# A change to a kernel

A Trainium2 kernel in Tile for eight cores. Each change is traced through the code before it is run; then its result is given, and at the end why.

## The inputs

From the reference program:

~~~python
D_MODEL = 1024
BATCH = 1
SEQ = 1024
DEPTH = 1
GRID_W = 64
CTX_LEN = 256
D_HYENA = D_MODEL // 2
SHORT_CONV = 3
FILTER_BANDS = 16
FILTER_EMB = 1 + 2 * FILTER_BANDS
FILTER_ORDER = 64
DECAY_TARGET = 1e-2
FAST_DECAY_PCT = 0.3
SLOW_DECAY_PCT = 1.5
HEAD_DIM = 64
D_ATTN = D_MODEL // 2
N_HEADS = D_ATTN // HEAD_DIM
N_KV_HEADS = N_HEADS // 4
GQA_GROUP = N_HEADS // N_KV_HEADS
D_KV = N_KV_HEADS * HEAD_DIM
WINDOW = 128
BLOCK = 128
NB_SIDE = WINDOW // BLOCK
KEYS_PER_BLOCK = (2 * NB_SIDE + 1) * BLOCK
ROPE_BASE = 10000.0
NEG_INF = -1e30
N_BRANCHES = 2
IN_SPLITS = (3 * D_HYENA, 3 * D_HYENA + D_ATTN, 3 * D_HYENA + D_ATTN + D_KV, 3 * D_HYENA + D_ATTN + 2 * D_KV)
IN_COLS = IN_SPLITS[-1] + N_BRANCHES * D_MODEL
N_GROUPS = 4
EXPERTS_PER_GROUP = 4
N_EXPERTS = N_GROUPS * EXPERTS_PER_GROUP
TOP_K = 2
D_EXPERT = D_MODEL // 4
LN_EPS = 1e-5
DEEPNORM_ALPHA = (2.0 * DEPTH) ** 0.25
DEEPNORM_BETA = (8.0 * DEPTH) ** -0.25
~~~

The reference program's inputs, by name, type and shape, before any split over the cores:

~~~text
x: bfloat16 [1, 1024, 1024]
c: bfloat16 [1, 1024]
ctx: bfloat16 [1, 256, 1024]
c_ctx: bfloat16 [1024]
ada_w: bfloat16 [1, 1024, 6144]
ada_b: bfloat16 [1, 6144]
w_in: bfloat16 [1, 1024, 4352]
hy_conv_w: bfloat16 [1, 3, 1, 1536]
hy_conv_b: bfloat16 [1, 1536]
hy_w1: bfloat16 [1, 33, 64]
hy_b1: bfloat16 [1, 64]
hy_w2: bfloat16 [1, 64, 64]
hy_b2: bfloat16 [1, 64]
hy_w3: bfloat16 [1, 64, 64]
hy_b3: bfloat16 [1, 64]
hy_w4: bfloat16 [1, 64, 1024]
hy_freq: bfloat16 [1, 64]
hy_bias: bfloat16 [1, 512]
attn_sinks: bfloat16 [1, 8]
w_branch_hy: bfloat16 [1, 512, 1024]
w_branch_attn: bfloat16 [1, 512, 1024]
w_out: bfloat16 [1, 1024, 1024]
ln1_g: bfloat16 [1, 1024]
ln1_b: bfloat16 [1, 1024]
w_group: bfloat16 [1, 1024, 4]
b_group: bfloat16 [1, 4]
w_router: bfloat16 [1, 1024, 16]
b_router: bfloat16 [1, 16]
w_gate_e: bfloat16 [1, 16, 1024, 256]
w_up_e: bfloat16 [1, 16, 1024, 256]
w_down_e: bfloat16 [1, 16, 256, 1024]
ln2_g: bfloat16 [1, 1024]
ln2_b: bfloat16 [1, 1024]
~~~

## The kernel

This version passes the check below. Parts that the changes do not touch are left out, as marked.

~~~python
import math
import ml_dtypes
import numpy as np
import concourse.bass as bass
from concourse import mybir
F32 = mybir.dt.float32
BF = mybir.dt.bfloat16
ACT = mybir.ActivationFunctionType
ALU = mybir.AluOpType
AX = mybir.AxisListType
GROUPS = [list(range(8))]
ALPHA = 2.0 ** 0.25
EPS = 1e-5
L = 1024
NEG = -1e30
def _tables():
    bf = ml_dtypes.bfloat16
    t = {}
    i = np.arange(L, dtype=np.float64)
    ang = np.pi * np.outer(2 * i + 1, 2 * i + 1) / 4096.0
    t["ctab"] = np.cos(ang).astype(bf)
    phi = np.pi * (i + 0.5) / 2048.0
# ... lines 23 to 38 left out
    col = np.tile(np.arange(64), 16)
    ra = np.concatenate([row[:, None] * inv, col[:, None] * inv], -1)
    ra = np.tile(np.repeat(ra.T, 2, axis=0), (2, 1))
# ... lines 42 to 52 left out
    t["cst"] = cst.astype(bf)
    cst2 = np.zeros((128, 4, 128), np.float32)
    cst2[:, 0] = np.arange(1, 129)[None]
    cst2[:, 1] = np.where(q <= k, 1.0, 0.0)
    al = np.float32(ALPHA).astype(bf).astype(np.float64)
    cst2[:, 2] = np.eye(128) * al
    cst2[:, 3] = np.eye(128) * (ALPHA - al)
    t["cst2"] = cst2.astype(bf)
    t["idf"] = np.eye(128, dtype=np.float32)
    return t
def input_shard_spec():
    a = ("core_a", "core_b", "hbm")
    return {
        "x": (None, a, None),
        "ctx": (None, a, None),
        "w_gate_e": (None, a, None, None),
        "w_up_e": (None, a, None, None),
        "w_down_e": (None, a, None, None),
    }
def kernel(tc, ins, outs):
# ... lines 73 to 75 left out
    V, S, G, PE, SY = nc.vector, nc.scalar, nc.gpsimd, nc.tensor, nc.sync
    def gather(out, in_, stream, pattern="R p f -> S p R f", **kw):
        with tc.collective(replica_groups=GROUPS, shared_outs=[out], sems=1, stream=stream) as cc:
            inc = cc.remote_dma_broadcast_einops(out, in_, remote_sem=cc.sems[0], **(kw or {"repeat": pattern}))
            cc.wait_inc(cc.sems[0], inc, acquire=[out])
    with tc.sbuf_pool(name="cpool", bufs=1) as cp, tc.sbuf_pool(name="work", bufs=2) as wp, \
            tc.psum_pool(name="ps", bufs=4) as pp, tc.tile_pool(name="dr", bufs=1, space=bass.MemoryType.DRAM) as dp:
        def sb(shape, dt=BF, name=None, tag=None):
            return cp.tile(shape, dt, name=name, tag=tag or name)
        def bank(dt=F32):
            return pp.tile([128, 512 if dt == F32 else 1024], dt, name="bank", tag="bank")
        adaw = ins["ada_w"][0].rearrange("(p k) n -> p k n", k=8)
        xs = sb([128, 1024], BF, "xs")
        S.dma_start(out=xs[:], in_=ins["x"][0])
        cs = sb([32, 1024], BF, "cs", "s2")
        S.dma_start(out=cs[:], in_=ins["ctx"][0])
# ... lines 92 to 99 left out
        S.dma_start(out=cst[:], in_=tab["cst"][:])
# ... lines 101 to 118 left out
        cols = [(wA[:, :, 0:64], pid * 64 + 1024), (wA[:, :, 64:128], pid * 64),
                (wB[:, :, 0:64], pid * 64 + 512), (wB[:, :, 64:128], kv + 2176),
                (wQ[:, :, 0:64], pid * 64 + 1536), (wQ[:, :, 64:128], kv + 2048)]
        for dst, off in cols[0:2]:
            SY.dma_start(out=dst, in_=win[:, :, bass.ds(off, 64)])
        def warm(n):
            pw = bank()
            for _ in range(n):
                PE.matmul(pw[:], ident, cst[:, 1:5, :].rearrange("p a b -> p (a b)"), start=True, stop=True)
        onesb = sb([128, 128], BF, "onesb")
        V.memset(onesb[:], 1.0)
        onef = sb([1, 128], F32, "onef")
        V.memset(onef[:], 1.0)
        mhalf = sb([128, 1], F32, "mhalf")
        V.memset(mhalf[:], -0.5)
        w1f = sb([97, 128], F32, "w1f")
        V.memset(w1f[:], 0.0)
        w2f = sb([128, 2, 128], F32, "w2f")
        V.memset(w2f[:], 0.0)
        upA = sb([128, 1026], BF, "upA", "s9")
        up1 = sb([64, 1026], BF, "up1", "s8")
        for t in (upA, up1):
            V.memset(t[:, 0:1], 0.0)
            V.memset(t[:, 1025:1026], 0.0)
        def stats(srcs, n=128):
            st = wp.tile([128, 2, 6], F32, name="bnst", tag="bnst")
            for j in range(2):
                V.bn_stats(out=st[0:n, j, :], in_=srcs[j])
            mv = wp.tile([128, 2], F32, name="bnmv", tag="bnmv")
            V.bn_aggr(out=mv[0:n], in_=st[0:n])
            rs = wp.tile([128, 1], F32, name="bnrs", tag="bnrs")
            V.tensor_scalar(out=rs[0:n], in0=mv[0:n, 1:2], scalar1=EPS, scalar2=None, op0=ALU.add)
            G.tensor_tensor(out=rs[0:n], in0=rs[0:n], in1=mhalf[0:n], op=ALU.pow)
            return mv, rs
        def halves(t, n=128):
            return [t[0:n, 0:512], t[0:n, 512:1024]]
        with tc.manual_schedule(engines={mybir.EngineType.PE, mybir.EngineType.DVE, mybir.EngineType.Activation, mybir.EngineType.SP}):
            mine = sb([128, 8, 160], BF, "mine")
            xh = sb([128, 1024], BF, "xh", "s0")
            ch = sb([32, 1024], BF, "ch", "s1")
            sc = sb([128, 8, 2], BF, "sc")
            evs = [sb([128, 8, 640], BF, f"ev{j}", f"big{j}") for j in range(2)]
            mv, rs = stats(halves(xs))
            mvc, rsc = stats(halves(cs, 32), 32)
            V.tensor_scalar(out=xh[:], in0=xs[:], scalar1=mv[:, 0:1], scalar2=rs[:], op0=ALU.subtract, op1=ALU.mult)
            V.tensor_scalar(out=ch[:], in0=cs[:], scalar1=mvc[0:32, 0:1], scalar2=rsc[0:32], op0=ALU.subtract, op1=ALU.mult)
            S.activation(sc[:], cin[:], ACT.Silu)
            pt = bank(BF)
# ... lines 167 to 171 left out
            V.tensor_copy(mine[:, 0:4, 0:128], pt[:, 0:512].rearrange("p (k t) -> p k t", k=4))
            S.copy(mine[:, 4:8, 0:128], pt[:, 512:1024].rearrange("p (k t) -> p k t", k=4))
            V.tensor_copy(mine[:, :, 128:160], pc[:, 0:256].rearrange("p (k t) -> p k t", k=8))
            for j in range(2):
                gather(evs[j][:], mine[:, 4 * j:4 * j + 4, :].rearrange("p k t -> p (k t)"), "x" if j == 0 else "y")
            cwr = sb([4, 3, 64], BF, "cwr")
            V.memset(cwr[0:1, 0, 0:1], 0.0)
            SY.dma_start(out=cwr[0:3], in_=ins["hy_conv_w"][0, :, 0, :].rearrange("t (j c) -> t j c", j=3)[:, :, bass.ds(pid * 64, 64)])
            SY.dma_start(out=cwr[3:4], in_=ins["hy_conv_b"][:].rearrange("o (j c) -> o j c", j=3)[:, :, bass.ds(pid * 64, 64)])
            for dst, off in cols[2:6]:
                SY.dma_start(out=dst, in_=win[:, :, bass.ds(off, 64)])
            decay = sb([128, 8, 64], F32, "decay", "s4")
            SY.dma_start(out=decay[:], in_=tab["decay"][:, bass.ds(pid * 64, 64)].rearrange("(k p) c -> p k c", p=128))
# ... lines 185 to 188 left out
            for h in range(2):
                SY.dma_start(out=ctab[h][:], in_=tab["ctab"][:].rearrange("(k p) n -> p k n", p=128)[:, :, 512 * h:512 * h + 512])
            rope = sb([128, 2, 1024], BF, "rope", "x1")
            SY.dma_start(out=rope[:], in_=tab["rope"][:])
            tw = sb([128, 8, 2], F32, "tw")
# ... lines 194 to 200 left out
            SY.dma_start(out=adaB[:], in_=adaw[:, :, bass.ds(pid * 512 + 2048, 512)])
            cst2 = sb([128, 4, 128], BF, "cst2")
            SY.dma_start(out=cst2[:], in_=tab["cst2"][:])
            idf = sb([128, 128], F32, "idf")
            SY.dma_start(out=idf[:], in_=tab["idf"][:])
# ... lines 206 to 210 left out
            SY.dma_start(out=brb[:, 4:20], in_=ins["b_router"][:])
            wed = sb([128, 2, 2, 1024], BF, "wed")
            for e in range(2):
                SY.dma_start(out=wed[:, e], in_=ins["w_down_e"][0, e].rearrange("(k p) n -> p k n", p=128))
            pa = bank()
            for j in range(2):
                for k in range(8):
                    PE.matmul(pa[:, 2 * j:2 * j + 2], adaA[:, k, 128 * j:128 * j + 128], sc[:, k, :], start=(k == 0), stop=False)
                PE.matmul(pa[:, 2 * j:2 * j + 2], adab[:, 128 * j:128 * j + 128], onesb[0:1, 0:2], start=False, stop=True)
            mA = sb([128, 4], F32, "mA")
            V.tensor_copy(mA[:], pa[:, 0:4])
# ... lines 222 to 230 left out
            frq = sb([128, 1], F32, "frq")
            V.tensor_scalar(out=frq[:], in0=fb[:, 0:1], scalar1=1.0 / (2 * math.pi), scalar2=None, op0=ALU.mult)
            fbb = sb([128, 3], F32, "fbb")
            V.tensor_scalar(out=fbb[:], in0=fb[:, 1:4], scalar1=frq[:], scalar2=None, op0=ALU.mult)
            def layer(l, src):
                ps = bank()
                PE.matmul(ps[:], w1f[:] if l == 0 else w2f[:, l - 1, :], src[:], start=True, stop=True)
                a = wp.tile([128, 512], F32, name="fa", tag="w2a")
                V.tensor_scalar(out=a[:], in0=ps[:], scalar1=frq[:], scalar2=fbb[:, l:l + 1], op0=ALU.mult, op1=ALU.add)
                rr = wp.tile([128, 512], F32, name="fr", tag="w2b")
                V.tensor_scalar(out=rr[:], in0=a[:], scalar1=12582912.0, scalar2=12582912.0, op0=ALU.add, op1=ALU.subtract)
                V.tensor_tensor(out=a[:], in0=a[:], in1=rr[:], op=ALU.subtract)
                hdn = wp.tile([128, 512], F32 if l < 2 else BF, name="hdn", tag="hdn")
                S.activation(hdn[:], a[:], ACT.Sin, scale=2 * math.pi)
                return hdn
# ... lines 246 to 254 left out
            def modulated(k):
                o, i_, s1, s2 = hT[:, k, :].rearrange("p (r t) -> p r t", r=8), evk[k][:, :, 0:128], mod[:, 8 + k, 0:1], mod[:, k, 0:1]
                if k % 4 == 3:
                    S.activation(o, i_, ACT.Identity, bias=s2, scale=s1)
                else:
                    V.tensor_scalar(out=o, in0=i_, scalar1=s1, scalar2=s2, op0=ALU.mult, op1=ALU.add)
# ... lines 261 to 268 left out
            def proj(w):
                ps = [bank(), bank()]
                for k in range(8):
                    for n in range(2):
                        PE.matmul(ps[n][:], w[:, k, :], hT[:, k, 512 * n:512 * n + 512], start=(k == 0), stop=(k == 7))
                return ps
            def conv(dst, up, c, n):
                t = wp.tile([128, 1024], BF, name="cv", tag="w2b")
                V.tensor_scalar(out=t[0:n], in0=up[0:n, 1:1025], scalar1=c[0:n, 1:2], scalar2=c[0:n, 3:4], op0=ALU.mult, op1=ALU.add)
                V.scalar_tensor_tensor(out=t[0:n], in0=up[0:n, 0:1024], scalar=c[0:n, 0:1], in1=t[0:n], op0=ALU.mult, op1=ALU.add)
                V.scalar_tensor_tensor(out=dst, in0=up[0:n, 2:1026], scalar=c[0:n, 2:3], in1=t[0:n], op0=ALU.mult, op1=ALU.add)
# ... lines 280 to 348 left out
            def rope_(n):
                s_ = slice(512 * n, 512 * n + 512)
                psw = bank()
                PE.matmul(psw[:], cst[:, 1, :], qk[:, s_], start=True, stop=True)
                ta = wp.tile([128, 512], BF, name="ta", tag="xa", bufs=1)
                tb = wp.tile([128, 512], BF, name="tb", tag="xb", bufs=1)
                V.tensor_tensor(out=ta[:], in0=qk[:, s_], in1=rope[:, 0, s_], op=ALU.mult)
                V.tensor_tensor(out=tb[:], in0=psw[:], in1=rope[:, 1, s_], op=ALU.mult)
                V.tensor_tensor(out=rot[:, s_], in0=ta[:], in1=tb[:], op=ALU.add)
                V.tensor_copy(kk[:, s_], rot[64:128, s_])
            tho = sb([128, 8, 256], BF, "tho", "m8a")
            open_ = {}
            def gates(t, u):
                if u == 0:
                    open_[t] = bank()
                pg = open_[t]
                for k in range(8):
                    PE.matmul(pg[:, 256 * u:256 * u + 256], hT[:, k, 128 * (t + u):128 * (t + u) + 128],
                              wG[:, k].rearrange("p j c -> p (j c)"), start=(k == 0), stop=(k == 7))
                if u == 1:
                    S.activation(tho[:, t:t + 2, :], pg[:].rearrange("p (u c) -> p u c", u=2), ACT.Tanh, scale=0.5)
# ... lines 370 to 401 left out
            modd = dp.tile([1, 4096], F32, name="modd")
# ... lines 403 to 411 left out
            def dft(h):
                fp = pp.tile([128, 4, 4, 64], F32, name="fp", tag="sp", bufs=2)
                for kc in range(4):
                    for t in range(8):
                        PE.matmul(fp[:, kc].rearrange("p a c -> p (a c)"), ctab[h][:, t, 128 * kc:128 * kc + 128],
                                  R4[:, t].rearrange("p a c -> p (a c)"), start=(t == 0), stop=(t == 7))
                return fp
            def spectrum(h, fp):
# ... lines 420 to 423 left out
                Hr = wp.tile(sh3, BF, name="Hr", tag="Hr")
                Hi = wp.tile(sh3, BF, name="Hi", tag="Hi")
                t1, t2, t3, t4 = (wp.tile(sh3, F32, name=f"t{i}", tag=f"t{i}", bufs=1) for i in range(4))
# ... lines 427 to 435 left out
                m = [wp.tile(sh3, BF, name=f"m{i}", tag=f"m{i}") for i in range(4)]
# ... lines 437 to 442 left out
            def inverse():
                py = [bank(), bank()]
                for kc in range(8):
                    for j, yy in enumerate((Yr, Yz)):
                        for n in range(2):
                            mv_ = ctab[n][:, kc, :] if j == 0 else ctab[1 - n][:, kc, ::-1]
                            PE.matmul(py[n][64 * n:64 * n + 64, :], yy[:, kc, :], mv_, start=(j == 0 and kc == 0), stop=(j == 1 and kc == 7))
                V.tensor_tensor(out=Yc[64:128, 0:4, :], in0=py[0][0:64, :].rearrange("p (a b) -> p a b", b=128),
                                in1=x0l[:].rearrange("p (a b) -> p a b", b=128), op=ALU.mult)
                V.tensor_tensor(out=Yc[64:128, 4:8, :], in0=py[1][64:128, :].rearrange("p (a b) -> p a b", b=128),
                                in1=vx0[64:128, 512:1024].rearrange("p (a b) -> p a b", b=128), op=ALU.mult)
            st = {}
            def blocks(n):
                return [n] + ([n - 1] if n > 0 else []) + ([n + 1] if n < 7 else [])
            def smm(n):
                q = rot[0:64, 128 * n:128 * n + 128]
                sp = pp.tile([128, 1024], F32, name="sp", tag="sp", bufs=2)
                PE.matmul(sp[:, 0:256], q, kc_[:], start=True, stop=True)
                for i, bl in enumerate(blocks(n)):
                    o = 256 + 128 * i
                    PE.matmul(sp[:, o:o + 128], q, kk[:, 128 * bl:128 * bl + 128], start=True, stop=(bl == n))
                    if bl != n:
                        PE.matmul(sp[:, o:o + 128], ident, cst[:, 2 if bl < n else 3, :], start=False, stop=True)
                st["s", n] = sp
            def smx(n):
                sp = st.pop(("s", n))
                nk = 256 + 128 * len(blocks(n))
                mx = wp.tile([128, 1], F32, name="mx", tag="mx")
                V.reduce_max(out=mx[:], in_=sp[:, 0:nk], axis=AX.X)
                nm = wp.tile([128, 1], F32, name="nm", tag="nm")
                V.tensor_scalar(out=nm[:], in0=mx[:], scalar1=-0.125, scalar2=nsink[:], op0=ALU.mult, op1=ALU.min)
                P = wp.tile([128, 640], BF, name="P", tag="P")
                sm = wp.tile([128, 2], F32, name="sm", tag="sm")
                S.activation(P[:, 0:nk], sp[:, 0:nk], ACT.Exp, bias=nm[:], scale=0.125, accum_out=sm[:, 0:1])
                S.activation(sm[:, 1:2], nm[:], ACT.Exp, bias=psink[:])
                st[n] = (P, sm, nk)
            def flip(n):
                P, sm, nk = st[n]
                den = wp.tile([128, 1], F32, name="den", tag="den")
                V.tensor_tensor(out=den[:], in0=sm[:, 0:1], in1=sm[:, 1:2], op=ALU.add)
                V.reciprocal(out=den[:], in_=den[:])
                Pn = wp.tile([128, 640], BF, name="Pn", tag="Pn")
                V.tensor_scalar(out=Pn[:, 0:nk], in0=P[:, 0:nk], scalar1=den[:], scalar2=None, op0=ALU.mult)
                ptp = bank(BF)
                for i in range(nk // 128):
                    PE.transpose(ptp[:, 128 * i:128 * i + 128], Pn[:, 128 * i:128 * i + 128], ident)
                PT = wp.tile([128, 640], BF, name="PT", tag="PT")
                S.copy(PT[:, 0:nk], ptp[:, 0:nk])
                st[n] = PT
            def values(n):
                PT = st.pop(n)
                if n % 4 == 0:
                    st["po"] = bank()
                po = st["po"]
                vals = [vc[:, 0, :], vc[:, 1, :]] + [va[:, bl, :] for bl in blocks(n)]
                for i, vv in enumerate(vals):
                    PE.matmul(po[0:64, 128 * (n % 4):128 * (n % 4) + 128], vv, PT[:, 128 * i:128 * i + 128], start=(i == 0), stop=(i == len(vals) - 1))
                if n % 4 == 3:
                    S.copy(Yc[0:64, n - 3:n + 1, :], po[0:64, :].rearrange("p (a b) -> p a b", b=128))
            f0 = dft(0)
            spectrum(0, f0)
# ... lines 504 to 514 left out
            wbo = sb([128, 2, 8, 1024], BF, "wbo_", "wbo")
            wb, wo = wbo[:, 0], wbo[:, 1]
            SY.dma_start(out=wb[64:128], in_=ins["w_branch_hy"][0].rearrange("(r c) n -> c r n", c=64))
            SY.dma_start(out=wb[0:64], in_=ins["w_branch_attn"][0].rearrange("(r c) n -> c r n", c=64))
            SY.dma_start(out=wo, in_=ins["w_out"][0].rearrange("(k p) n -> p k n", p=128))
            g1b, g2b = (sb([128, 1024], F32, f"bc{h}", f"tc{h}") for h in range(2))
            for t, o in ((g1b, 0), (g2b, 3072)):
# ... lines 522 to 524 left out
            SY.dma_start(out=g8[8:16], in_=ins["ln1_b"][0].rearrange("(k p) -> k p", p=128))
            s8_ = sb([16, 128], F32, "s8_")
            SY.dma_start(out=s8_[:], in_=modd[0, 1024:3072].rearrange("(k p) -> k p", p=128))
            mg = sb([128, 1024], BF, "mg", "s11")
            mgT = sb([128, 8, 128], BF, "mgT", "s12")
            r4 = lambda ap: ap.rearrange("p (a b) -> p a b", b=128)
            we = sb([128, 2, 2, 8, 256], BF, "we", "ht")
            weg, weu = we[:, 0], we[:, 1]
            for e in range(2):
                SY.dma_start(out=weg[:, e], in_=ins["w_gate_e"][0, e].rearrange("(k p) f -> p k f", p=128))
                SY.dma_start(out=weu[:, e], in_=ins["w_up_e"][0, e].rearrange("(k p) f -> p k f", p=128))
            lnp = sb([128, 4, 1024], BF, "lnp", "m8a")
            for j, n in enumerate(["ln1_g", "ln1_b", "ln2_g", "ln2_b"]):
                SY.dma_start(out=lnp[:, j, :], in_=ins[n][:].to_broadcast([128, 1024]))
            g1h = sb([128, 1024], BF, "g1h", "s9")
            g2h = sb([128, 1024], BF, "g2h", "s8")
            fill = {0: (4, 1), 1: (6, 0), 2: (6, 1)}
            for n in range(8):
                if n < 6:
                    smm(n + 2)
                flip(n)
                if n < 6:
                    smx(n + 2)
                if n == 3:
                    S.activation(g1h[:], g1b[:], ACT.Copy, scale=0.5)
                if n == 7:
                    S.copy(g2h[:], g2b[:])
                if n > 3:
                    V.tensor_tensor(out=wo[:, n - 4, :], in0=wo[:, n - 4, :], in1=g1h[:], op=ALU.mult)
                if n in fill:
                    gates(*fill[n])
# ... lines 556 to 559 left out
        gather(th[:].rearrange("p r j c -> p r (j c)"), tho[:], "y", rearrange="R p S f -> S p R f")
        Ya = sb([128, 8, 128], BF, "Ya", "s13")
        gather(Ya[:], Yc[:], "x", rearrange="R p S f -> S p R f")
        with tc.manual_schedule(engines={mybir.EngineType.PE, mybir.EngineType.DVE, mybir.EngineType.Activation}):
            lh = sb([128, 8, 3], F32, "lh")
# ... lines 565 to 569 left out
            PE.transpose(psc[:, 0:16], s8_[:], idf[0:16, 0:16])
            sT = sb([128, 16], F32, "sT")
            V.tensor_copy(sT[:, 0:8], psc[:, 0:8])
            V.tensor_scalar(out=sT[:, 8:16], in0=psc[:, 8:16], scalar1=1.0, scalar2=None, op0=ALU.add)
            wm = sb([128, 8, 20], F32, "wm")
            V.tensor_tensor(out=wm[:], in0=wr[:], in1=sT[:, 8:16].unsqueeze(2).to_broadcast([128, 8, 20]), op=ALU.mult)
            wg = sb([128, 8, 20], F32, "wg")
            V.tensor_tensor(out=wg[:], in0=wm[:], in1=lh[:, :, 0:1].to_broadcast([128, 8, 20]), op=ALU.mult)
            prw = bank()
            for k in range(8):
                PE.matmul(prw[0:3, 0:20], lh[:, k, :], wm[:, k, :], start=(k == 0), stop=(k == 7))
            prs = bank()
            for k in range(8):
                PE.matmul(prs[0:1, 0:20], sT[:, k:k + 1], wr[:, k, :], start=(k == 0), stop=(k == 7))
            rows = sb([3, 20], F32, "rows")
            V.tensor_copy(rows[:], prw[0:3, 0:20])
            V.tensor_tensor(out=br[:], in0=br[:], in1=prs[0:1, 0:20], op=ALU.add)
            pco = bank()
            for j in range(3):
                PE.matmul(pco[:, 32 * j:32 * j + 20], idf[0:3, j:j + 1].to_broadcast([3, 128]), rows[:], start=True, stop=True)
            PE.matmul(pco[:, 96:116], onef[:], br[:], start=True, stop=True)
            rcc = sb([128, 4, 20], F32, "rcc")
            V.tensor_copy(rcc[:], pco[:, 0:128].rearrange("p (a b) -> p a b", b=32)[:, :, 0:20])
            shb = sb([128, 8], BF, "shb")
            V.tensor_copy(shb[:], sT[:, 0:8])
            pbe = bank()
            for j in range(2):
                for e in range(2):
                    for f in range(2):
                        q = 4 * j + 2 * e + f
                        for k in range(8):
                            PE.matmul(pbe[:, q:q + 1], we[:, j, e, k, 128 * f:128 * f + 128], shb[:, k:k + 1], start=(k == 0), stop=(k == 7))
            ebias = sb([128, 2, 2, 2], F32, "ebias")
            V.tensor_copy(ebias[:], pbe[:, 0:8].rearrange("p (j e f) -> p j e f", j=2, e=2))
            for k in range(4, 8):
                V.tensor_tensor(out=wo[:, k, :], in0=wo[:, k, :], in1=g1h[:], op=ALU.mult)
            for k in range(8):
                if k < 5:
                    S.activation(we[:, :, :, k, :], we[:, :, :, k, :], ACT.Copy, scale=sT[:, 8 + k:9 + k])
                else:
                    V.tensor_scalar(out=we[:, :, :, k, :], in0=we[:, :, :, k, :], scalar1=sT[:, 8 + k:9 + k], scalar2=None, op0=ALU.mult)
            warm(3)
            br_ = []
            for n in range(2):
                s_ = slice(512 * n, 512 * n + 512)
                ph_, pa_ = bank(), bank()
                for r in range(8):
                    PE.matmul(ph_[:], Ya[64:128, r, :], wb[64:128, r, s_], start=(r == 0), stop=(r == 7))
                    PE.matmul(pa_[:], Ya[0:64, r, :], wb[0:64, r, s_], start=(r == 0), stop=(r == 7))
                br_.append((ph_, pa_))
            for n in range(2):
                s_ = slice(512 * n, 512 * n + 512)
                ph_, pa_ = br_[n]
                ma = wp.tile([128, 512], BF, name="ma", tag="xa", bufs=1)
                mb = wp.tile([128, 512], BF, name="mb", tag="xb", bufs=1)
                V.scalar_tensor_tensor(out=r4(ma[:]), in0=th[:, 4 * n:4 * n + 4, 0, :], scalar=1.0, in1=r4(ph_[:]), op0=ALU.add, op1=ALU.mult)
                V.scalar_tensor_tensor(out=r4(mb[:]), in0=th[:, 4 * n:4 * n + 4, 1, :], scalar=1.0, in1=r4(pa_[:]), op0=ALU.add, op1=ALU.mult)
                V.tensor_tensor(out=mg[:, s_], in0=ma[:], in1=mb[:], op=ALU.add)
            for n in range(2):
                for f in range(2):
                    V.tensor_tensor(out=wed[:, n, f, :], in0=wed[:, n, f, :], in1=g2h[:], op=ALU.mult)
            x1 = sb([128, 1024], F32, "x1", "x1")
            pxo = pp.tile([128, 2, 512], F32, name="pxo", tag="sp", bufs=2)
            for m in range(2):
                for j in range(2):
                    PE.matmul(pxo[:, m, :], cst2[:, 2 + j, :], xs[:, 512 * m:512 * m + 512], start=(j == 0), stop=False)
            for n in range(2):
                pmg = bank(BF)
                for k in range(4):
                    PE.transpose(pmg[:, 128 * k:128 * k + 128], mg[:, 512 * n + 128 * k:512 * n + 128 * k + 128], ident)
                S.copy(mgT[:, 4 * n:4 * n + 4, :], pmg[:, 0:512].rearrange("p (a b) -> p a b", b=128))
                if n == 0:
                    for k in range(4):
                        for m in range(2):
                            PE.matmul(pxo[:, m, :], mgT[:, k, :], wo[:, k, 512 * m:512 * m + 512], start=False, stop=False)
            for m in range(2):
                for k in range(4, 8):
                    PE.matmul(pxo[:, m, :], mgT[:, k, :], wo[:, k, 512 * m:512 * m + 512], start=False, stop=(k == 7))
        xp = sb([128, 1024], F32, "xp", "wG")
        x1T = sb([128, 8, 128], F32, "x1T", "q4")
        for n in range(2):
            S.copy(xp[:, 512 * n:512 * n + 512], pxo[:, n, :])
            pt2 = bank()
            for k in range(4):
                kk_ = 4 * n + k
                PE.transpose(pt2[:, 128 * k:128 * k + 128], xp[:, 128 * kk_:128 * kk_ + 128], idf[:])
            S.copy(x1T[:, 4 * n:4 * n + 4, :], pt2[:].rearrange("p (a b) -> p a b", b=128))
        pr = bank()
        for k in range(8):
            PE.matmul(pr[:, 0:20], x1T[:, k, :], wg[:, k, :], start=(k == 0), stop=(k == 7))
        done = []
        def norm_affine(dst, src_, mul, add):
            mv, rs = stats([src_[:, 0:512], src_[:, 512:1024]])
            done.extend([mv, rs])
            for n in range(2):
                s_ = slice(512 * n, 512 * n + 512)
                V.scalar_tensor_tensor(out=dst[:, s_], in0=src_[:, s_], scalar=mv[:, 0:1], in1=mul[:, s_], op0=ALU.subtract, op1=ALU.mult)
            for n in range(2):
                s_ = slice(512 * n, 512 * n + 512)
                V.scalar_tensor_tensor(out=dst[:, s_], in0=dst[:, s_], scalar=rs[:], in1=add[:, s_], op0=ALU.mult, op1=ALU.add)
        norm_affine(x1, pxo[:].rearrange("p a b -> p (a b)"), lnp[:, 0, :], lnp[:, 1, :])
        mv0, rs0 = done
        lt0 = sb([128, 20], F32, "lt0")
        V.scalar_tensor_tensor(out=lt0[:], in0=rcc[:, 0, :], scalar=mv0[:, 0:1], in1=pr[:, 0:20], op0=ALU.mult, op1=ALU.subtract)
        lt1 = sb([128, 20], F32, "lt1")
        V.scalar_tensor_tensor(out=lt1[:], in0=lt0[:], scalar=rs0[:], in1=rcc[:, 1, :], op0=ALU.mult, op1=ALU.subtract)
        mv, rs = stats(halves(x1))
        lt = sb([128, 20], F32, "lt")
        V.scalar_tensor_tensor(out=lt[:], in0=rcc[:, 2, :], scalar=mv[:, 0:1], in1=lt1[:], op0=ALU.mult, op1=ALU.add)
        nrs = sb([128, 1], F32, "nrs")
        V.tensor_scalar(out=nrs[:], in0=rs[:], scalar1=-1.0, scalar2=None, op0=ALU.mult)
        nmr = sb([128, 1], F32, "nmr")
        V.tensor_tensor(out=nmr[:], in0=mv[:, 0:1], in1=nrs[:], op=ALU.mult)
        h2b = sb([128, 1024], BF, "h2b", "s8")
        for n in range(2):
            S.activation(h2b[:, 512 * n:512 * n + 512], x1[:, 512 * n:512 * n + 512], ACT.Identity, bias=nmr[:], scale=rs[:])
        lg = sb([128, 20], F32, "lg")
        V.scalar_tensor_tensor(out=lg[:], in0=lt[:], scalar=nrs[:], in1=rcc[:, 3, :], op0=ALU.mult, op1=ALU.add)
        gm = sb([128, 1], F32, "gm")
        V.reduce_max(out=gm[:], in_=lg[:, 0:4], axis=AX.X)
        ohb = sb([128, 4], BF, "ohb")
        V.tensor_scalar(out=ohb[:], in0=lg[:, 0:4], scalar1=gm[:], scalar2=None, op0=ALU.is_ge)
        pps = bank()
        PE.matmul(pps[:, 0:4], cst2[:, 1, :], ohb[:], start=True, stop=True)
        PE.matmul(pps[0:1, 8:12], onesb[:, 0:1], ohb[:], start=True, stop=True)
        pmk = sb([128, 4], BF, "pmk")
        V.tensor_tensor(out=pmk[:], in0=pps[:, 0:4], in1=ohb[:], op=ALU.mult)
        perm = []
        for rd in range(2):
            pe_ = sb([128, 4, 64], BF, f"perm{rd}")
            V.tensor_tensor(out=pe_[:], in0=cst2[:, 0, 64 * rd:64 * rd + 64].unsqueeze(1).to_broadcast([128, 4, 64]),
                            in1=pmk[:].unsqueeze(2).to_broadcast([128, 4, 64]), op=ALU.is_equal)
            perm.append(pe_)
        mo = sb([128, 7, 2048], BF, "mo", "wbo")
        rcv = [sb([128, 2, 8, 256], BF, f"rcv{rd}", f"big{rd}") for rd in range(2)]
        def spread(rd, h):
            sp = pp.tile([128, 4, 4, 64], F32, name="spm", tag="sp", bufs=2)
            for k in range(4):
                PE.matmul(sp[:, k].rearrange("p g w -> p (g w)"), h2b[:, 128 * (4 * h + k):128 * (4 * h + k) + 128],
                          perm[rd][:].rearrange("p g w -> p (g w)"), start=True, stop=True)
            snd = mo[:, 2 * rd + h, :].rearrange("p (g d k w) -> p g d k w", g=4, d=2, k=4)
            S.copy(snd[:, :, 0], sp[:].rearrange("p k g w -> p g k w"))
        def double(rd, h):
            snd = mo[:, 2 * rd + h, :].rearrange("p (g d f) -> p g d f", g=4, d=2)
            V.tensor_copy(snd[:, :, 1], snd[:, :, 0])
            gather(rcv[rd][:, h], mo[:, 2 * rd + h, :].rearrange("p (s f) -> p s f", s=8), "xy"[h], rearrange="R p S f -> S p R f")
        gsnd = [mo[:, 4, 1024 * rd:1024 * rd + 1024].rearrange("p (s f) -> p s f", s=8) for rd in range(2)]
        grc = [sb([128, 8, 128], BF, f"grc{rd}", ("s13", "s12")[rd]) for rd in range(2)]
        def send_gates(rd):
            pg_ = sb([128, 4, 4, 64], BF, f"pgt{rd}", f"s{4 + rd}")
            V.tensor_tensor(out=pg_[:], in0=perm[rd][:].unsqueeze(2).to_broadcast([128, 4, 4, 64]),
                                                in1=gat[:].rearrange("p (g e) -> p g e", e=4).unsqueeze(3).to_broadcast([128, 4, 4, 64]), op=ALU.mult)
            for b in range(2):
                pgb = bank()
                PE.matmul(pgb[:], onesb[:], pg_[:, 2 * b:2 * b + 2].rearrange("p g e w -> p (g e w)"), start=True, stop=True)
                S.copy(gsnd[rd][:, 4 * b:4 * b + 4, :], pgb[:].rearrange("p (s f) -> p s f", s=4))
            gather(grc[rd][:], gsnd[rd], "a", rearrange="R p S f -> S p R f")
        with tc.manual_schedule(engines={mybir.EngineType.DVE, mybir.EngineType.PE}):
            oh = sb([128, 4], F32, "oh")
            V.tensor_scalar(out=oh[:], in0=ohb[:], scalar1=-NEG, scalar2=-NEG, op0=ALU.mult, op1=ALU.subtract)
            ml = sb([128, 16], F32, "ml")
            V.tensor_tensor(out=ml[:].rearrange("p (g e) -> p g e", e=4), in0=lg[:, 4:20].rearrange("p (g e) -> p g e", e=4),
# ... lines 732 to 734 left out
            ng = sb([128, 2], F32, "ng")
            V.tensor_scalar(out=ng[:, 0:1], in0=gm[:], scalar1=-1.0, scalar2=None, op0=ALU.mult)
            V.tensor_scalar(out=ng[:, 1:2], in0=m8[:, 0:1], scalar1=-1.0, scalar2=None, op0=ALU.mult)
            eg = sb([128, 4], F32, "eg")
            dn = sb([128, 2], F32, "dn")
            S.activation(eg[:], lg[:, 0:4], ACT.Exp, bias=ng[:, 0:1], accum_out=dn[:, 0:1])
            ee = sb([128, 16], F32, "ee")
            S.activation(ee[:], ml[:], ACT.Exp, bias=ng[:, 1:2])
            spread(0, 0)
            spread(0, 1)
            double(0, 0)
            sel = sb([128, 16], F32, "sel")
            V.scalar_tensor_tensor(out=sel[:], in0=ml[:], scalar=m8[:, 1:2], in1=ee[:], op0=ALU.is_ge, op1=ALU.mult)
            V.reduce_sum(out=dn[:, 1:2], in_=sel[:], axis=AX.X)
            dd = sb([128, 1], F32, "dd")
            V.tensor_tensor(out=dd[:], in0=dn[:, 0:1], in1=dn[:, 1:2], op=ALU.mult)
            V.reciprocal(out=dd[:], in_=dd[:])
            gat = sb([128, 16], BF, "gat")
            V.tensor_scalar(out=gat[:], in0=sel[:], scalar1=dd[:], scalar2=None, op0=ALU.mult)
            double(0, 1)
            send_gates(0)
            PT = {}
            def transposed(rd):
                ptp = bank(BF)
                for g in range(4):
                    for n in range(2):
                        PE.transpose(ptp[64 * n:64 * n + 64, 128 * g:128 * g + 128], perm[rd][:, g, :], ident)
                pt_ = sb([128, 4, 128], BF, f"PTr{rd}")
                S.copy(pt_[:], ptp[:, 0:512].rearrange("p (g t) -> p g t", g=4))
                PT[rd] = pt_
            transposed(0)
            warm(8)
        cnt = sb([1, 4], F32, "cnt")
        V.tensor_copy(cnt[:], pps[0:1, 8:12])
        call = sb([1, 8, 4], F32, "call")
        gather(call[:], cnt[:], "a")
        cmx = sb([1, 1], F32, "cmx")
        V.reduce_max(out=cmx[:], in_=call[:].rearrange("p a b -> p (a b)"), axis=AX.X)
        cmi = sb([1, 1], mybir.dt.int32, "cmi")
        V.tensor_copy(cmi[:], cmx[:])
        hid = [[[sb([128, 512], BF, f"hid{rd}{e}{f}", f"s{[[0, 1, 2, 3], [6, 7, 9, 10]][rd][2 * e + f]}") for f in range(2)] for e in range(2)] for rd in range(2)]
        def up(rd):
            for e in range(2):
# ... lines 778 to 784 left out
                for f in range(2):
                    sg = wp.tile([128, 512], BF, name="sg", tag="sg")
                    S.activation(sg[:], ps[f][0][:], ACT.Silu, bias=ebias[:, 0, e, f:f + 1])
                    sgg = wp.tile([128, 512], BF, name="sgg", tag="P")
                    V.tensor_tensor(out=sgg[:].rearrange("p (r w) -> p r w", w=64), in0=sg[:].rearrange("p (r w) -> p r w", w=64),
                                    in1=grc[rd][:, :, 64 * e:64 * e + 64], op=ALU.mult)
                    V.scalar_tensor_tensor(out=hid[rd][e][f][:], in0=ps[f][1][:], scalar=ebias[:, 1, e, f:f + 1], in1=sgg[:], op0=ALU.add, op1=ALU.mult)
        def down(rd, ysnd, c):
            for r2 in range(4):
                pd = bank()
                for u in range(2):
                    R = 2 * r2 + u
                    for i in range(4):
                        for n in range(2):
                            PE.matmul(pd[64 * n:64 * n + 64, 256 * u:256 * u + 256], hid[rd][i // 2][i % 2][:, 64 * R:64 * R + 64],
                                      wed[:, i // 2, i % 2, 512 * n + 256 * c:512 * n + 256 * c + 256], start=(i == 0), stop=(i == 3))
                (S.copy if r2 % 2 == 0 else V.tensor_copy)(ysnd[:, 2 * r2:2 * r2 + 2, :], pd[:].rearrange("p (u f) -> p u f", u=2))
        up(0)
        ys0 = sb([128, 2, 8, 256], BF, "ys0", "tc1")
        yrc0 = sb([128, 2, 8, 256], BF, "yrc0", "big0")
        x2 = sb([128, 2, 2, 256], F32, "x2", "wG")
        st2 = sb([128, 2, 6], F32, "st2")
        cv = lambda ap, c: ap.rearrange("p (n c f) -> p n c f", n=2, c=2)[:, :, c, :]
        def combine(rd, yrc, c):
            py = pp.tile([128, 2, 512], F32, name="pyo", tag="sp", bufs=2)
            for R in range(8):
                for n in range(2):
                    PE.matmul(py[:, n, 0:256], PT[rd][64 * n:64 * n + 64, R // 2, :], yrc[64 * n:64 * n + 64, c, R, :],
                              start=(R == 0), stop=(R == 7))
            return py
# ... lines 815 to 817 left out
        full = nc.values_load(cmi[0:1, 0:1], min_val=0, max_val=128)
        with tc.If(full > 64):
            for h in range(2):
                spread(1, h)
# ... lines 822 to 828 left out
                down(1, ys1, c)
                gather(yrc1[:, c], ys1, "xy"[c], rearrange="R p S f -> S p R f")
            for c in range(2):
                py = combine(1, yrc1, c)
                V.scalar_tensor_tensor(out=cv(x1[:], c), in0=py[:, :, 0:256], scalar=1.0 / ALPHA, in1=cv(x1[:], c), op0=ALU.mult, op1=ALU.add)
        for c in range(2):
            py = combine(0, yrc0, c)
            V.scalar_tensor_tensor(out=x2[:, c], in0=cv(x1[:], c), scalar=ALPHA, in1=py[:, :, 0:256], op0=ALU.mult, op1=ALU.add)
            V.bn_stats(out=st2[:, c, :], in_=x2[:, c].rearrange("p n f -> p (n f)"))
        mv2 = sb([128, 2], F32, "mv2")
        V.bn_aggr(out=mv2[:], in_=st2[:])
        rs2 = sb([128, 1], F32, "rs2")
        V.tensor_scalar(out=rs2[:], in0=mv2[:, 1:2], scalar1=EPS, scalar2=None, op0=ALU.add)
        G.tensor_tensor(out=rs2[:], in0=rs2[:], in1=mhalf[:], op=ALU.pow)
        nm2 = sb([128, 1], F32, "nm2")
        V.tensor_scalar(out=nm2[:], in0=mv2[:, 0:1], scalar1=rs2[:], scalar2=-1.0, op0=ALU.mult, op1=ALU.mult)
        ob = sb([128, 2, 2, 256], BF, "ob", "s8")
        xn2 = sb([128, 2, 2, 256], BF, "xn2", "s9")
        for c in range(2):
            S.activation(xn2[:, c], x2[:, c], ACT.Identity, bias=nm2[:], scale=rs2[:])
            V.tensor_tensor(out=xn2[:, c], in0=xn2[:, c], in1=cv(lnp[:, 2, :], c), op=ALU.mult)
            V.tensor_tensor(out=ob[:, c], in0=xn2[:, c], in1=cv(lnp[:, 3, :], c), op=ALU.add)
        for c in range(2):
            oa = sb([128, 8, 512], BF, f"oa{c}", f"big{c}")
            gather(oa[:], ob[:, c].rearrange("p n f -> p (n f)"), "xy"[c])
            for n in range(2):
                (SY if n == 0 else S).dma_start(out=outs[0][0].rearrange("(r p) f -> p r f", p=128)[:, :, 512 * n + 256 * c:512 * n + 256 * c + 256],
                                                in_=oa[:, :, 256 * n:256 * n + 256])
~~~

## The check

Each version is built for the chip and then run in the instruction-level simulator with its race detector on. The run must end, and the outputs must be finite and agree with the reference within bounds. A version can fail by a data race, a semaphore race, a deadlock, NaN or inf, wrong values, a read of memory that it has not written, or a refusal by the build. The simulator fills memory that was never written with NaN and refuses most reads of bytes that still belong to an earlier tile. Tile gives a tile its slot at its first write; tiles of one tag take their slots in the order in which the code first writes them, while other ready work may be reordered; a deadlock over slots is found when the kernel is built. The race detector takes semaphore waits and drains, with what follows from them, as order. Queue order serves between TensorE's matmuls and transposes, except in the row-tile case below; on another engine it does not order a compute instruction's write after an earlier compute instruction's read, whatever the distance. It also counts as data races, when nothing orders them, two engines on one PSUM bank and 32-partition quadrant, reads included; two matmuls from different row tiles of one tiling mode into one bank and quadrant; and two Pool instructions in which different Q7 cores both read or both write the same 16 partitions, the cores being counted from each operand's start partition. A wait on an engine's compute instruction covers its earlier compute instructions. Most reads of SBUF or PSUM bytes last written under another tensor's name are refused, padding included.

## Change 1, to the kernel above

~~~diff
--- before.py
+++ after.py
@@ -140,10 +140,11 @@
         for t in (upA, up1):
             V.memset(t[:, 0:1], 0.0)
             V.memset(t[:, 1025:1026], 0.0)
-        def stats(srcs, n=128):
-            st = wp.tile([128, 2, 6], F32, name="bnst", tag="bnst")
-            for j in range(2):
-                V.bn_stats(out=st[0:n, j, :], in_=srcs[j])
+        def stats(srcs, n=128, st=None):
+            if st is None:
+                st = wp.tile([128, 2, 6], F32, name="bnst", tag="bnst")
+                for j in range(2):
+                    V.bn_stats(out=st[0:n, j, :], in_=srcs[j])
             mv = wp.tile([128, 2], F32, name="bnmv", tag="bnmv")
             V.bn_aggr(out=mv[0:n], in_=st[0:n])
             rs = wp.tile([128, 1], F32, name="bnrs", tag="bnrs")
@@ -590,6 +591,17 @@
             PE.matmul(pco[:, 96:116], onef[:], br[:], start=True, stop=True)
             rcc = sb([128, 4, 20], F32, "rcc")
             V.tensor_copy(rcc[:], pco[:, 0:128].rearrange("p (a b) -> p a b", b=32)[:, :, 0:20])
+            for k in range(4, 8):
+                V.tensor_tensor(out=wo[:, k, :], in0=wo[:, k, :], in1=g1h[:], op=ALU.mult)
+            warm(6)
+            br_ = []
+            for n in range(2):
+                s_ = slice(512 * n, 512 * n + 512)
+                ph_, pa_ = bank(), bank()
+                for r in range(8):
+                    PE.matmul(ph_[:], Ya[64:128, r, :], wb[64:128, r, s_], start=(r == 0), stop=(r == 7))
+                    PE.matmul(pa_[:], Ya[0:64, r, :], wb[0:64, r, s_], start=(r == 0), stop=(r == 7))
+                br_.append((ph_, pa_))
             shb = sb([128, 8], BF, "shb")
             V.tensor_copy(shb[:], sT[:, 0:8])
             pbe = bank()
@@ -599,24 +611,6 @@
                         q = 4 * j + 2 * e + f
                         for k in range(8):
                             PE.matmul(pbe[:, q:q + 1], we[:, j, e, k, 128 * f:128 * f + 128], shb[:, k:k + 1], start=(k == 0), stop=(k == 7))
-            ebias = sb([128, 2, 2, 2], F32, "ebias")
-            V.tensor_copy(ebias[:], pbe[:, 0:8].rearrange("p (j e f) -> p j e f", j=2, e=2))
-            for k in range(4, 8):
-                V.tensor_tensor(out=wo[:, k, :], in0=wo[:, k, :], in1=g1h[:], op=ALU.mult)
-            for k in range(8):
-                if k < 5:
-                    S.activation(we[:, :, :, k, :], we[:, :, :, k, :], ACT.Copy, scale=sT[:, 8 + k:9 + k])
-                else:
-                    V.tensor_scalar(out=we[:, :, :, k, :], in0=we[:, :, :, k, :], scalar1=sT[:, 8 + k:9 + k], scalar2=None, op0=ALU.mult)
-            warm(3)
-            br_ = []
-            for n in range(2):
-                s_ = slice(512 * n, 512 * n + 512)
-                ph_, pa_ = bank(), bank()
-                for r in range(8):
-                    PE.matmul(ph_[:], Ya[64:128, r, :], wb[64:128, r, s_], start=(r == 0), stop=(r == 7))
-                    PE.matmul(pa_[:], Ya[0:64, r, :], wb[0:64, r, s_], start=(r == 0), stop=(r == 7))
-                br_.append((ph_, pa_))
             for n in range(2):
                 s_ = slice(512 * n, 512 * n + 512)
                 ph_, pa_ = br_[n]
@@ -625,14 +619,15 @@
                 V.scalar_tensor_tensor(out=r4(ma[:]), in0=th[:, 4 * n:4 * n + 4, 0, :], scalar=1.0, in1=r4(ph_[:]), op0=ALU.add, op1=ALU.mult)
                 V.scalar_tensor_tensor(out=r4(mb[:]), in0=th[:, 4 * n:4 * n + 4, 1, :], scalar=1.0, in1=r4(pa_[:]), op0=ALU.add, op1=ALU.mult)
                 V.tensor_tensor(out=mg[:, s_], in0=ma[:], in1=mb[:], op=ALU.add)
-            for n in range(2):
-                for f in range(2):
-                    V.tensor_tensor(out=wed[:, n, f, :], in0=wed[:, n, f, :], in1=g2h[:], op=ALU.mult)
+            ebias = sb([128, 2, 2, 2], F32, "ebias")
+            V.tensor_copy(ebias[:], pbe[:, 0:8].rearrange("p (j e f) -> p j e f", j=2, e=2))
+            for k in range(8):
+                V.tensor_scalar(out=we[:, :, :, k, :], in0=we[:, :, :, k, :], scalar1=sT[:, 8 + k:9 + k], scalar2=None, op0=ALU.mult)
             x1 = sb([128, 1024], F32, "x1", "x1")
-            pxo = pp.tile([128, 2, 512], F32, name="pxo", tag="sp", bufs=2)
+            pxo = [pp.tile([128, 1024], F32, name=f"pxo{m}", tag="sp", bufs=2)[:, 0:512] for m in range(2)]
             for m in range(2):
                 for j in range(2):
-                    PE.matmul(pxo[:, m, :], cst2[:, 2 + j, :], xs[:, 512 * m:512 * m + 512], start=(j == 0), stop=False)
+                    PE.matmul(pxo[m], cst2[:, 2 + j, :], xs[:, 512 * m:512 * m + 512], start=(j == 0), stop=False)
             for n in range(2):
                 pmg = bank(BF)
                 for k in range(4):
@@ -641,14 +636,16 @@
                 if n == 0:
                     for k in range(4):
                         for m in range(2):
-                            PE.matmul(pxo[:, m, :], mgT[:, k, :], wo[:, k, 512 * m:512 * m + 512], start=False, stop=False)
+                            PE.matmul(pxo[m], mgT[:, k, :], wo[:, k, 512 * m:512 * m + 512], start=False, stop=False)
             for m in range(2):
                 for k in range(4, 8):
-                    PE.matmul(pxo[:, m, :], mgT[:, k, :], wo[:, k, 512 * m:512 * m + 512], start=False, stop=(k == 7))
+                    PE.matmul(pxo[m], mgT[:, k, :], wo[:, k, 512 * m:512 * m + 512], start=False, stop=(k == 7))
         xp = sb([128, 1024], F32, "xp", "wG")
         x1T = sb([128, 8, 128], F32, "x1T", "q4")
+        st1 = sb([128, 2, 6], F32, "st1")
         for n in range(2):
-            S.copy(xp[:, 512 * n:512 * n + 512], pxo[:, n, :])
+            V.bn_stats(out=st1[:, n, :], in_=pxo[n])
+            S.copy(xp[:, 512 * n:512 * n + 512], pxo[n])
             pt2 = bank()
             for k in range(4):
                 kk_ = 4 * n + k
@@ -657,18 +654,13 @@
         pr = bank()
         for k in range(8):
             PE.matmul(pr[:, 0:20], x1T[:, k, :], wg[:, k, :], start=(k == 0), stop=(k == 7))
-        done = []
-        def norm_affine(dst, src_, mul, add):
-            mv, rs = stats([src_[:, 0:512], src_[:, 512:1024]])
-            done.extend([mv, rs])
-            for n in range(2):
-                s_ = slice(512 * n, 512 * n + 512)
-                V.scalar_tensor_tensor(out=dst[:, s_], in0=src_[:, s_], scalar=mv[:, 0:1], in1=mul[:, s_], op0=ALU.subtract, op1=ALU.mult)
-            for n in range(2):
-                s_ = slice(512 * n, 512 * n + 512)
-                V.scalar_tensor_tensor(out=dst[:, s_], in0=dst[:, s_], scalar=rs[:], in1=add[:, s_], op0=ALU.mult, op1=ALU.add)
-        norm_affine(x1, pxo[:].rearrange("p a b -> p (a b)"), lnp[:, 0, :], lnp[:, 1, :])
-        mv0, rs0 = done
+        mv0, rs0 = stats(None, st=st1)
+        for n in range(2):
+            s_ = slice(512 * n, 512 * n + 512)
+            V.scalar_tensor_tensor(out=x1[:, s_], in0=pxo[n], scalar=mv0[:, 0:1], in1=lnp[:, 0, s_], op0=ALU.subtract, op1=ALU.mult)
+        for n in range(2):
+            s_ = slice(512 * n, 512 * n + 512)
+            V.scalar_tensor_tensor(out=x1[:, s_], in0=x1[:, s_], scalar=rs0[:], in1=lnp[:, 1, s_], op0=ALU.mult, op1=ALU.add)
         lt0 = sb([128, 20], F32, "lt0")
         V.scalar_tensor_tensor(out=lt0[:], in0=rcc[:, 0, :], scalar=mv0[:, 0:1], in1=pr[:, 0:20], op0=ALU.mult, op1=ALU.subtract)
         lt1 = sb([128, 20], F32, "lt1")
@@ -753,6 +745,9 @@
             V.tensor_scalar(out=gat[:], in0=sel[:], scalar1=dd[:], scalar2=None, op0=ALU.mult)
             double(0, 1)
             send_gates(0)
+            for n in range(2):
+                for f in range(2):
+                    V.tensor_tensor(out=wed[:, n, f, :], in0=wed[:, n, f, :], in1=g2h[:], op=ALU.mult)
             PT = {}
             def transposed(rd):
                 ptp = bank(BF)
@@ -841,13 +836,15 @@
         V.tensor_scalar(out=rs2[:], in0=mv2[:, 1:2], scalar1=EPS, scalar2=None, op0=ALU.add)
         G.tensor_tensor(out=rs2[:], in0=rs2[:], in1=mhalf[:], op=ALU.pow)
         nm2 = sb([128, 1], F32, "nm2")
-        V.tensor_scalar(out=nm2[:], in0=mv2[:, 0:1], scalar1=rs2[:], scalar2=-1.0, op0=ALU.mult, op1=ALU.mult)
         ob = sb([128, 2, 2, 256], BF, "ob", "s8")
-        xn2 = sb([128, 2, 2, 256], BF, "xn2", "s9")
-        for c in range(2):
-            S.activation(xn2[:, c], x2[:, c], ACT.Identity, bias=nm2[:], scale=rs2[:])
-            V.tensor_tensor(out=xn2[:, c], in0=xn2[:, c], in1=cv(lnp[:, 2, :], c), op=ALU.mult)
-            V.tensor_tensor(out=ob[:, c], in0=xn2[:, c], in1=cv(lnp[:, 3, :], c), op=ALU.add)
+        xn2 = sb([128, 2, 256], BF, "xn2", "s9")
+        with tc.manual_schedule(engines={mybir.EngineType.DVE}):
+            V.scalar_tensor_tensor(out=x2[:, 0], in0=x2[:, 0], scalar=mv2[:, 0:1], in1=cv(lnp[:, 2, :], 0), op0=ALU.subtract, op1=ALU.mult)
+            V.tensor_scalar(out=nm2[:], in0=mv2[:, 0:1], scalar1=rs2[:], scalar2=-1.0, op0=ALU.mult, op1=ALU.mult)
+            S.activation(xn2[:], x2[:, 1], ACT.Identity, bias=nm2[:], scale=rs2[:])
+            V.scalar_tensor_tensor(out=ob[:, 0], in0=x2[:, 0], scalar=rs2[:], in1=cv(lnp[:, 3, :], 0), op0=ALU.mult, op1=ALU.add)
+            V.tensor_tensor(out=xn2[:], in0=xn2[:], in1=cv(lnp[:, 2, :], 1), op=ALU.mult)
+            V.tensor_tensor(out=ob[:, 1], in0=xn2[:], in1=cv(lnp[:, 3, :], 1), op=ALU.add)
         for c in range(2):
             oa = sb([128, 8, 512], BF, f"oa{c}", f"big{c}")
             gather(oa[:], ob[:, c].rearrange("p n f -> p (n f)"), "xy"[c])
~~~

### Trace

1. The diff in order.
 - `stats` gains `st=None`; when a tile is given, the `bnst` tile and its `bn_stats` are skipped.
 - After `rcc`: the `wo` k=4..7 products, `warm(6)` and the `br_` matmuls move up, ahead of `shb` and `pbe`. Tag `bank`, 4 slots.
 - The old positions of those lines go. `ebias` and the `we` scaling come after `mg`, and the scaling runs wholly on VectorE.
 - The `wed` products with `g2h` leave this block.
 - `pxo` becomes two tiles of tag `sp`, each viewed as `[:, 0:512]`.
 - New `st1` (cpool), one `bn_stats` per `pxo[n]`. `norm_affine` is written out.
 - The `wed` products with `g2h` reappear after `send_gates(0)`.
 - The tail: half 0 on VectorE with `x2[:, 0]` in place, half 1 through a smaller `xn2`.

2. `stats`. The call `stats(None, st=st1)` runs `V.bn_aggr(out=mv[0:n], in_=st[0:n])` with n=128. Both rows of `st1` are written by `V.bn_stats(out=st1[:, n, :], in_=pxo[n])` for n=0 and 1, and each input has 512 columns. Tags `bnmv` and `bnrs` have two slots, and `mv0` with the later `mv` fill the same two as before. This closes.

3. Does `pbe` lock against `br_` over `bank`? First writes run `prw, prs, pco, pw, ph0, pa0, ph1, pa1, pbe, pmg0, pmg1`. The four br_ tiles fill all four slots, so `pbe` waits for one to be released. `ph0` is released by the `ma` instruction of n=0 on VectorE. In VectorE's manual order, `shb` and `ma`, `mb`, `mg` stand before `ebias`, the reader of `pbe`. They need `th`, `Ya`, `wb` and the br_ banks, none of which needs `pbe`. So `pbe` takes the slot of `ph0`, `pmg0` that of `pa0`, `pmg1` that of `ph1`. No cycle.

4. Row tiles. `ph_` is fed from partitions 64:128 and `pa_` from 0:64, into separate banks. `pbe` follows in a slot only after VectorE has read it. The Trainium skill's PSUM page forbids different row tiles of one tiling mode in one bank at once; each row tile has its own bank here.

5. `ebias` and `we`. The eight columns of `pbe` read unscaled `we` through `shb`; `ebias` reads `pbe` on VectorE before the loop `for k in range(8)` scales `we`. The write after the TensorE reads is therefore behind a wait. Operand `sT[:, 8 + k:9 + k]` is a [128,1] fp32 scalar, legal as in the old k≥5 arm.

6. `pxo`. Each tile is 1024 fp32, 4 KiB, two banks, and `sp` has two slots, so `pxo0` and `pxo1` hold both. Earlier holders are the scores of `smm(6)` and `smm(7)`, finished by `smx` before. For n=0 the matmuls with k=0..3 and for the last k=4..7 go to each tile's first bank, start at j=0 of the `xs` pair, stop at k=7. Readers of a tile are `bn_stats`, the `xp` copy and the `x1` instruction. ScalarE and VectorE reading one bank is a collision on the chip, but Tile orders same-bank pairs within a tensor. The next `sp` user is `spread(0, 0)`, which needs `h2b`, later than `x1`. No cycle over `sp`.

7. The moved `wed` products: who still needs which bytes? The lines are
 `g1h = sb([128, 1024], BF, "g1h", "s9")`, `g2h = sb([128, 1024], BF, "g2h", "s8")`, and later `h2b = sb([128, 1024], BF, "h2b", "s8")`.
 The pool is `cpool` with `bufs=1`, so tag `s8` has one slot. `g2h` takes it at `S.copy(g2h[:], g2b[:])` in the n=7 trip of the attention loop. `h2b` takes it at its first write, `S.activation(h2b[:, 512 * n:...` for n=0, which must wait until every accessor of `g2h` is done.

8. Before the change the last accessors of `g2h` were the four `wed` products ahead of `pxo`, so the slot was free in time. Now they stand after `send_gates(0)`, inside `with tc.manual_schedule(engines={DVE, PE})`, as `V.tensor_tensor(out=wed[:, n, f, :], in0=wed[:, n, f, :], in1=g2h[:], op=ALU.mult)`.

9. Can VectorE run them earlier and free the slot? VectorE is in the manual set, so its order in the block is the code's: `oh`, `ml`, ..., `double(0, 0)`, `sel`, `dn`, `dd`, `gat`, `double(0, 1)`, the `pg_` product of `send_gates(0)`, then `wed`. `double(0, 0)` is `V.tensor_copy(snd[:, :, 1], snd[:, :, 0])`, and `snd[:, :, 0]` is written by `S.copy(snd[:, :, 0], sp[:]...)` in `spread(0, 0)`. That copy reads `sp`, filled by `PE.matmul(..., h2b[:, 128 * (4 * h + k):...], ...)` for k=0..3, that is `h2b` columns 0..511; `spread(0, 1)` reads 512..1023.

10. The chain for the first trip: the `h2b` write waits for the release of `g2h`; the release waits for the four `wed` products; those wait in VectorE's order behind `double(0, 0)`; `double(0, 0)` waits for `spread(0, 0)`; `spread(0, 0)` waits for `h2b`. It closes on itself. Could another slot serve? `bufs=1` and one tag leave none. Could the write of `h2b` go first? Tile does not give the slot while `g2h` has readers outstanding, so no overwrite and no stale read either.

11. Tail, briefly. `x2[:, 0]` becomes (x2−mean)·gain, then times `rs2` plus bias into `ob[:, 0]`; half 1 goes through `nm2`. `bn_aggr` has read `st2` before, and `x2[:, 0]` is not used again. The new `xn2` has 512 elements and matches `x2[:, 1]`. `ob` on `s8` comes after `h2b`. `x2` is written in place at the same addresses, and Tile orders the steps. This part holds.

12. `st1` adds 48 bytes per partition before padding; the total cannot be formed from the printed lines and growth is small. `_tables` and `spectrum`, partly left out, play no part in the cycle.

13. Weighing: every other place closes. The cycle over slot `s8` is independent of timing, since both the slot rule and VectorE's manual order fix it, and it is met at the build, ahead of any simulated run. The forecast is a deadlock over slots found when the kernel is built.

Verdict before the run: it deadlocks (chance of passing: 3 in 100).

### Result

The version deadlocked.

~~~text
concourse.bass_interp.DeadlockException: Deadlock detected!
Tile h2b_1388 (needed by I-1389, InstActivation from kernel.py::677) is waiting for a slot of tag 's8' of pool 'cpool' (bufs=1); all of that tag's slots are held by g2h_842.
If the tiles on a line above must be live at the same time, raise bufs= for their tag or give some of them another tag.
Core 0, ins I-1428, InstMatmult from kernel.py::700 deadlocked waiting for instruction I-1389, InstActivation from kernel.py::677 to complete in instruction I-1428
Core 0, ins I-1429, InstMatmult from kernel.py::700 deadlocked waiting for instruction I-1389, InstActivation from kernel.py::677 to complete in instruction I-1429
Core 0, ins I-1429, InstMatmult from kernel.py::700 deadlocked waiting for instruction I-1428, InstMatmult from kernel.py::700 to start in instruction I-1429
Core 0, ins I-1430, InstMatmult from kernel.py::700 deadlocked waiting for instruction I-1429, InstMatmult from kernel.py::700 to start in instruction I-1430
Core 0, ins I-1431, InstMatmult from kernel.py::700 deadlocked waiting for instruction I-1429, InstMatmu
~~~

## Trying a fix

Steps 7 to 10 found this: `h2b_1388` waits for the one `s8` slot, held by `g2h_842`, whose `wed` readers now follow `spread(0, 0)`. Those readers need a slot disjoint from `h2b`. Tag `tc0` gives `g2h` one, since `g1b` is last read at `n == 3`; none is added.

~~~diff
--- before.py
+++ after.py
@@ -539,5 +539,5 @@
                 SY.dma_start(out=lnp[:, j, :], in_=ins[n][:].to_broadcast([128, 1024]))
             g1h = sb([128, 1024], BF, "g1h", "s9")
-            g2h = sb([128, 1024], BF, "g2h", "s8")
+            g2h = sb([128, 1024], BF, "g2h", "tc0")
             fill = {0: (4, 1), 1: (6, 0), 2: (6, 1)}
             for n in range(8):
~~~

`h2b` then waits only for `up1`, and `g2h` for `g1b`, last read by an earlier instruction of the same ScalarE order. `g2h` needs 2 KiB against `g1b`'s 4 KiB, so the space total stays. A left-out line might put another tile on `tc0` before the `wed` products, and the first build never reached a run, so a race or wrong value could still show. Both seem unlikely. Chance of passing: 85 in 100.

The patched version passed the check.

The patched version passed, so the slot cycle is gone and no left-out use of `tc0` locked; it was not run on a chip. The patch cures the fault and keeps every hunk, though none was tested alone. "`h2b` then waits only for `up1`" holds at most for its slot: its activation also reads `x1`, `nmr` and `rs`. A tag of its own for `g2h` would cost 2 KiB more per partition.

## Why change 1 failed

Deciding rule: a tile gets its slot at its first write, and a tag with `bufs=1` serves one live tile. The message and the check's text state it. In the passing kernel `g2h` was last read ahead of `pxo`, before `h2b`'s first write.

The build stops while the instructions are being ordered, so no program exists and nothing reaches a chip.

The trace in hindsight. The forecast was right, by the cause that the message names. Steps 7 to 10 decided it, and they hold.

The result settles that the slot is not handed over early and that the `wed` products are not run ahead of the manual order. The patched version keeps the other hunks unchanged, so its build and run show no fault in the `bank` order of step 3, `pxo` in step 6 and the tail in step 11; none of these was run in the failing version. Step 6's end of the earlier `sp` holders leaned partly on left-out lines.

To carry over. When the last reader of a tile is moved later, look up the next tile on that tile's tag and check that the moved reader does not wait, through its data, a slot or a manually ordered engine's queue, for work that needs the next tile.
